# A change to a kernel

A Trainium2 kernel in raw Bass. Each change is traced through the code before it is run; then its result is given, and at the end why.

## The inputs

From the reference program:

~~~python
D_MODEL = 1024
BATCH = 1
SEQ = 256
DEPTH = 1
GRID_W = 64
CTX_LEN = 256
EPS = 1e-6
ROPE_THETA = 10000.0
Q_BLOCK = 128
DIFF_HEADS = 4
DIFF_HEAD_DIM = 64
DIFF_V_DIM = 2 * DIFF_HEAD_DIM
DIFF_WIDTH = DIFF_HEADS * DIFF_V_DIM
DIFF_SCALE = DIFF_HEAD_DIM ** -0.5
MLA_HEADS = 4
MLA_NOPE = 128
MLA_ROPE = 64
MLA_V = 128
MLA_Q_RANK = 256
MLA_KV_RANK = 128
MLA_WIDTH = MLA_HEADS * MLA_V
MLA_SCALE = (MLA_NOPE + MLA_ROPE) ** -0.5
MIX_WIDTH = DIFF_WIDTH + MLA_WIDTH
ROPE_PAIRS = DIFF_HEAD_DIM // 4
IN_SPLITS = (DIFF_HEADS * 2 * DIFF_HEAD_DIM,
             DIFF_HEADS * 2 * DIFF_HEAD_DIM,
             DIFF_HEADS * DIFF_V_DIM,
             MLA_Q_RANK,
             MLA_KV_RANK,
             MLA_ROPE)
IN_COLS = sum(IN_SPLITS)
N_EXPERTS = 32
TOP_K = 4
D_FF = 1024
SWIGLU_LIMIT = 7.0
SWIGLU_ALPHA = 1.702
MOE_BLOCK = 128
PLE_DIM = 256
MIX_WIDTH_2 = D_MODEL
POOL_WIDTH = MIX_WIDTH_2 // 2
POOL_WINDOWS = (2, 4, 8, 16)
N_POOL_GROUPS = len(POOL_WINDOWS)
def setup_inputs(seed=0):
    out = dict(first_inputs(seed))
    for name, value in second_inputs(seed + 1).items():
        if name != "x":
            out[name + "_2"] = value
    return out
def setup_inputs(seed=0):
    import zlib
    import numpy as np
    out = dict(_drawn_inputs(seed))
    spreads = {}
    factors = {'attn_norm_w': 3.856,
     'q_norm_w': 8.0,
     'kv_norm_w': 8.0,
     'lambda_q1': 4.064,
     'lambda_q2': 64.0,
     'lambda_k2': 3.886,
     'subln_w': 12.773,
     'router_b': 26.702,
     'b1': 28.535,
     'b2': 35.641,
     'attn_sinks_2': 5.295,
     'ln1_b_2': 2.892,
     'ln2_b_2': 3.158,
     'b_ple_gate_2': 8.0,
     'ffn_norm_w': 4.26}
    for name, (base, spread) in spreads.items():
        noise = np.random.default_rng([zlib.crc32(name.encode()), seed]).standard_normal(out[name].shape)
        drawn = base * np.exp(spread * noise) if base else spread * noise
        out[name] = __import__('jax').numpy.asarray(drawn.astype(out[name].dtype))
    for name, factor in factors.items():
        out[name] = (out[name] * factor).astype(out[name].dtype)
    return out
~~~

## The kernel

This version passes the check below. Parts that the changes do not touch are left out, as marked.

~~~python
from contextlib import ExitStack
import concourse.bass as bass
from concourse import mybir
F32 = mybir.dt.float32
F32R = mybir.dt.float32r
I32 = mybir.dt.int32
U32 = mybir.dt.uint32
ALU = mybir.AluOpType
ACT = mybir.ActivationFunctionType
AX = mybir.AxisListType.X
P = 128
D = 1024
KD = D // P
T = 256
NT = T // P
EPS = 1e-6
H = 4
DQ, DK, DV, CQ, CKV, KR = 0, 512, 1024, 1536, 1792, 1920
IN_COLS = 1984
Q_RANK, KV_RANK, NOPE, ROPE = 256, 128, 128, 64
DIFF_SCALE = 64 ** -0.5
MLA_SCALE = (NOPE + ROPE) ** -0.5
LAM_INIT = 0.8 - 0.6
KEYS = 2 * T
E = 32
TOP_K = 4
FF = 1024
CAP = 64
ROUNDS = T // CAP
LIMIT = 7.0
ALPHA = 1.702
IN2 = 1280
LN_EPS = 1e-5
DEEPNORM = 2.0 ** 0.25
FF2 = 4096
QH, KVH, HD = 8, 2, 64
SLOPES = [2.0 ** (-8.0 * (h + 1) / QH) for h in range(QH)]
SLOTS = 12
SLOT = 2048
ADA0 = [("ada0", k) for k in range(KD)]
W_IN = [("w_in", k) for k in range(KD)]
MLA = [("w_uq", 0), ("w_ukv", 0)]
ADA12 = [(f"ada{t}", k) for t in (1, 2) for k in range(KD)]
W_OUT = [("w_out", j) for j in range(4)]
FRONT = ADA0 + W_IN + MLA + ADA12 + W_OUT
PAIRS = E // 2
PAIR_BLOCKS = [("w1", k, i) for k in range(4) for i in range(2)] + [("w2", j, i) for j in range(2) for i in range(2)]
PAIR_CHUNKS = 2 * len(PAIR_BLOCKS)
N_FRONT = len(FRONT)
N_MOE = PAIRS * PAIR_CHUNKS
assert PAIR_CHUNKS == 2 * SLOTS
BACK = ([("w_in2", k) for k in range(KD)] + [("w_out2", j) for j in range(4)]
        + [("ff1", 0)] + [c for j in range(15) for c in (("ff1", j + 1), ("ff2", j))] + [("ff2", 15)]
        + [("w_ple", 0)] + [("gate", j) for j in range(4)])
CHUNK = {c: n for n, c in enumerate(FRONT)}
CHUNK.update({c: N_FRONT + N_MOE + n for n, c in enumerate(BACK)})
ROUNDED = 4
BACK_SLOTS = SLOTS - ROUNDED
SPLIT = [c for c in BACK if c[0] != "w_ple"]
N_BEFORE = N_FRONT + N_MOE
FREED_BY_PAIR = [(n % SLOTS, n) for n in range(N_BEFORE - SLOTS, N_BEFORE) if n % SLOTS < BACK_SLOTS]
SLOT_OF, USE_OF, AFTER = {}, {}, {}
# ... lines 63 to 70 left out
SPLIT_FROM = 2
N_PROJ = CHUNK[("w_in", KD - 1)] + 1
# ... lines 73 to 75 left out
FRONT_TILES = (
# ... lines 77 to 82 left out
UNITS = [("d", h, t) for h in range(H) for t in range(NT)] + [("m", h, t) for h in range(H) for t in range(NT)]
def attention_order(n_units):
    order = []
    for i in range(n_units + 2):
        if i < n_units:
            order.append(("score", i))
        if 1 <= i <= n_units:
            order.append(("turn", i - 1))
        if i >= 2:
            order.append(("value", i - 2))
    return order
def skewed_order(n_units):
    order = []
    for i in range(n_units + 3):
        for what, u in (("score", i), ("mix", i - 1), ("turn", i - 2), ("value", i - 3)):
            if 0 <= u < n_units:
                order.append((what, u))
    return order
# ... lines 101 to 107 left out
FRONT_TILES += [f"mixT{j}" for j in range(4)] + [f"wo{t}_{n}" for t in range(NT) for n in range(2)]
FRONT_TILES += [f"hfT0_{j}" for j in range(4)] + ["logits"] + [f"hfT1_{j}" for j in range(4)] + ["rank"]
UNITS2 = [(h, b) for h in range(QH // 2) for b in range(NT)]
BACK_TILES = [f"xT{j}" for j in range(4)] + [f"in{t}_{n}" for t in range(NT) for n in range(3)]
# ... lines 112 to 116 left out
def place_tiles():
    held, at = [0] * 8, {}
    def put(name, bank):
        at[name] = (bank, held[bank])
        held[bank] += 1
    for part in (FRONT_TILES, BACK_TILES):
        for n, name in enumerate(part):
# ... lines 124 to 133 left out
GATE_BANKS, UP_BANKS, GATHER_BANKS, OUT_BANKS = (0, 1), (2, 3), (4, 5), (6, 7)
TURN_BANKS, SHARE_BANK, MIX_BANKS = GATE_BANKS, UP_BANKS[0], GATHER_BANKS
def build(nc, a, out):
    with ExitStack() as ctx:
        address = {}
        def sb(name, shape, dt=F32):
            t = ctx.enter_context(nc.sbuf_tensor(name, shape, dt))
            size = 4
            for n in shape[1:]:
                size *= n
            address[name] = nc.sbuf_base - size
            return t
        def over(name, shape, place, skip=0):
            return nc.alloc_sbuf_tensor_at(name, shape, F32, offset=address[place] + 4 * skip)
        sems, count = {}, {}
        def sem(name):
            if name not in sems:
                sems[name] = ctx.enter_context(nc.semaphore(name))
                count[name] = 0
            return sems[name]
        banks = [ctx.enter_context(nc.psum_tensor(f"bank{i}", [P, 512], F32)) for i in range(8)]
        ring = sb("ring", [P, SLOTS, SLOT])
        ident = sb("ident", [P, P])
        ones = sb("ones", [P, P])
        xc = sb("xc", [P, 4, D])
        xn = sb("xn", [P, 4, D])
        hT = sb("hT", [P, KD, KEYS])
# ... lines 161 to 179 left out
        kr = sb("kr", [P, 4, 2, ROPE])
        dkT = xc[:, 0:2, :].rearrange("p a (h k) -> p (a h) k", h=2)
        dqT = sb("dqT", [P, H, T])
        cqT = cq[:]
# ... lines 184 to 197 left out
        hfT = hT[:, 4:8, :].rearrange("p k (a t) -> p (k a) t", a=2)
        rw = xc[:, 1, 0:KD * E].rearrange("p (k e) -> p k e", k=KD)
        rb = sb("rb", [1, E])
        logit = sb("logit", [P, NT, E])
# ... lines 202 to 232 left out
        final_w, ln1g, ln1b, gf = (bc[:, n, :] for n in range(4))
        ln2g, ln2b = xc[:, 0, :], xc[:, 1, :]
        bands = hT[:, 4:8, :].rearrange("p g (k t) -> p g k t", k=NT)
        w_pool = cq[:].rearrange("p t (g c) -> p (t g) c", g=2)
# ... lines 237 to 239 left out
        b_gate = dv[:, 0:2, :].rearrange("p t c -> p (t c)")
        x2 = xc[:, 2:4, :]
        u_tok, q_tok = dk[:, 0:2, :], dk[:, 2:4, :]
        k_tok = dq[:, 0, :].rearrange("p (t h a c) -> p t h a c", t=NT, h=KVH, a=2)
# ... lines 244 to 255 left out
        b1rows = over("b1rows", [2 * E, 2 * FF], "dv")
        b2rows = over("b2rows", [2 * E, D], "xc")
        w_hi = over("w_hi", [P, ROUNDED, SLOT], "ring", BACK_SLOTS * SLOT)
        w_lo = over("w_lo", [P, BACK_SLOTS, SLOT], "ring")
# ... lines 260 to 272 left out
        def full(name):
            return sem(f"bank_full{tile_at[name][0]}")
        def drained(name):
            return sem(f"bank_drained{tile_at[name][0]}")
        def use(name):
            return tile_at[name][1]
        def bank(name):
            return banks[tile_at[name][0]]
        def claim(pe, name):
            if use(name):
                pe.wait_ge(drained(name), use(name))
            return bank(name)
        def take(eng, name):
            eng.wait_ge(full(name), use(name) + 1)
            return bank(name)
        def wait_read(eng, name):
            eng.wait_ge(drained(name), use(name) + 1)
        def stepper(eng, link):
            def step(ins, name=None, tile=None, wait=True):
                if tile is not None:
                    s, v = drained(tile), use(tile) + 1
                else:
                    s = sem(name or link)
                    count[name or link] += 1
                    v = count[name or link]
                ins.then_inc(s, 1)
                if wait:
                    eng.wait_ge(s, v)
            return step
        def ring_wait(eng, chunk):
            eng.wait_ge(sem(f"landed{SLOT_OF[chunk]}"), 16 * USE_OF[chunk])
        def slot(chunk):
            return ring[:, SLOT_OF[chunk], :]
# ... lines 306 to 319 left out
        def in_hi(k):
            n = k - SPLIT_FROM
            return in_hi_a[:, n, 0:IN_COLS] if n < SLOTS - KD else in_hi_b[:, n - (SLOTS - KD), 0:IN_COLS]
        def splits_at(j):
            return [SPLIT.index(c) for c in (("ff1", j + 2), ("ff2", j + 1)) if c in SPLIT]
        def width(kind):
            return IN2 if kind == "w_in2" else SLOT
        def round_weights(act, n):
            chunk = SPLIT[n]
            if n >= ROUNDED:
                used_wait(act, SPLIT[n - ROUNDED])
            ring_wait(act, chunk)
            w = width(chunk[0])
            act.activation(w_hi[:, n % ROUNDED, 0:w].bitcast(F32R), slot(chunk)[:, 0:w], ACT.Copy)\
                .then_inc(sem("w_rounded"), 1)
        def rest_of_weights(dve, n):
            chunk = SPLIT[n]
            w = width(chunk[0])
            dve.wait_ge(sem("w_rounded"), n + 1)
            dve.tensor_tensor(w_lo[:, SLOT_OF[chunk], 0:w].bitcast(F32R), slot(chunk)[:, 0:w],
                              w_hi[:, n % ROUNDED, 0:w], ALU.subtract).then_inc(sem("w_split"), 1)
        def split_weights(pe, chunk):
            n = SPLIT.index(chunk)
            pe.wait_ge(sem("w_split"), n + 1)
            return (w_hi[:, n % ROUNDED, :].bitcast(F32R), w_lo[:, SLOT_OF[chunk], :].bitcast(F32R))
# ... lines 345 to 364 left out
        def load_chunk(sp, chunk):
            src, cols, parts = source(*chunk)
            dst = slot(chunk)[:, cols]
            if parts:
                dst = dst.rearrange("p (k n) -> p k n", k=parts)
            b = CHUNK[chunk] - N_BEFORE
            if b >= BACK_SLOTS:
                used_wait(sp, BACK[b - BACK_SLOTS])
            elif AFTER[chunk] > 0:
                sp.wait_ge(sem("ring_freed"), AFTER[chunk])
            sp.dma_start(dst, src).then_inc(sem(f"landed{SLOT_OF[chunk]}"), 16)
        def max_no(u, c):
            return sum(2 if k == "d" else 1 for k, _, _ in UNITS[:u]) + c + 1
        MAIN, OVER = "", "over_"
        def moe(name, which):
            return sem(which + name)
        def mine(i):
            return slice(CAP * i, CAP * i + CAP)
        def freed_by(n, i, which):
            return n * PAIR_CHUNKS + ((N_FRONT if which == MAIN else SLOTS) + i + 1)
        def block_slot(i):
            return (N_FRONT + 2 * i) % SLOTS
        def by_twos(x, turned=False):
            if turned:
                return x.rearrange("p (k r s) -> p k r s", k=2, r=2)
            return x.rearrange("p (k s r) -> p k r s", k=2, r=2)
        def by_fours(x):
            return x.rearrange("p (s r) -> p r s", r=4)
        def load_most(eng):
            wait_read(eng, "rank")
            return eng.value_load(most_i[0:1, 0:1], min_val=0, max_val=T)
        def pair_loads(sp, n, pair, which):
            for i, (kind, k, second) in enumerate(PAIR_BLOCKS):
                expert = pair * 2 + second
                if kind == "w1":
                    src = a["w1"][0, expert, k * 2 * P:(k + 1) * 2 * P, :].rearrange("(p r) n -> p (r n)", p=P)
                else:
                    src = a["w2"][0, expert, k * 4 * P:(k + 1) * 4 * P, :].rearrange("(p r) n -> p (r n)", p=P)
                s = block_slot(i)
                sp.wait_ge(moe("ring_freed", which),
                           n * PAIR_CHUNKS + ((N_FRONT if which == MAIN else SLOTS) + 2 * i + 2 - SLOTS))
                sp.dma_start(ring[:, s:s + 2, :].rearrange("p a n -> p (a n)"), src)\
                    .then_inc(moe(f"block_landed{s // 2}", which), 16)
        def sp_overflow(sp):
            count_ = load_most(sp)
            with sp.If(count_ > CAP):
                sp.wait_ge(sem("ring_freed"), N_FRONT + N_MOE)
                for r in range(1, ROUNDS):
                    with sp.If(count_ > r * CAP):
                        with sp.Fori(0, PAIRS) as pair:
                            pair_loads(sp, pair + (r - 1) * PAIRS, pair, OVER)
                        sp.wait_ge(moe("ring_freed", OVER), SLOTS + r * N_MOE)
        def block_landed(pe, n, i, which):
            pe.wait_ge(moe(f"block_landed{block_slot(i) // 2}", which), (n * 2 + (2 * i // SLOTS + 1)) * 16)
        def rows_of(i, rows):
            s = block_slot(i)
            return ring[:, s:s + 2, :].rearrange("p a n -> p (a n)").rearrange("p (r n) -> p r n", r=rows)
        def gather(pe, n, which, y_read):
            pe.wait_ge(moe("sel_ready", which), n + 1)
            if y_read is not None:
                pe.wait_ge(moe("y_added", which), y_read)
            for k in range(KD):
                for t in range(NT):
                    m = pe.matmul(banks[GATHER_BANKS[k // 4]][:, k % 4 * P:(k % 4 + 1) * P], hf[:, t, k * P:(k + 1) * P],
                                  sel[:, t, :], start=t == 0, stop=t == 1, skip_group_check=True)
            m.then_inc(moe("xt_full", which), 1)
        def hidden(pe, n, which):
            pe.wait_ge(moe("xt_read", which), n + 1)
            for k in range(KD):
# ... lines 434 to 437 left out
                for q, bank_no in enumerate(GATE_BANKS + UP_BANKS):
                    for i in range(2):
                        m = pe.matmul(banks[bank_no][mine(i), :], gathered[:, k, mine(i)],
                                      rows_of(at + i, 2)[:, k % 2, q * 512:(q + 1) * 512],
                                      start=k == 0, stop=k == KD - 1, skip_group_check=True)
                    if k == KD - 1 and q == 1:
                        m.then_inc(moe("gate_full", which), 1)
                if k % 2 == 1:
                    m.then_inc(moe("ring_freed", which), 4)
                if k == 5:
                    pe.wait_ge(sem("bias_split"), 2)
                    pe.wait_ge(moe("selg_ready", which), n + 1)
                    for q, bank_no in enumerate(GATE_BANKS + UP_BANKS):
                        m = pe.matmul(banks[bank_no][:], pick[:].bitcast(F32R),
                                      b1rows[:, q * 512:(q + 1) * 512].bitcast(F32R),
                                      start=False, stop=False, skip_group_check=True)
        def pe_rest(pe, n, which, ahead):
            for half in range(2):
                pe.wait_ge(moe("gated", which), n * 2 + (half + 1))
                for j in range(4):
                    m = pe.transpose(banks[TURN_BANKS[half]][:, j * P:(j + 1) * P],
                                     act_rows[:, half * 4 + j, :], ident[:])
                m.then_inc(moe("turned", which), 1)
                if half == 0:
                    pe.wait_ge(moe("selg_ready", which), n + 1)
                    for t in range(NT):
                        m = pe.transpose(banks[SHARE_BANK][:, t * P:(t + 1) * P], selg[:, t, :], ident[:])
                    m.then_inc(moe("share_full", which), 1)
            for j in range(2):
# ... lines 467 to 469 left out
                for c in range(2):
                    for r in range(4):
                        for i in range(2):
                            k = 4 * j + r
                            m = pe.matmul(banks[OUT_BANKS[c]][mine(i), :], actT[:, k, mine(i)],
                                          rows_of(8 + 2 * j + i, 4)[:, r, c * 512:(c + 1) * 512],
                                          start=k == 0, stop=k == KD - 1, skip_group_check=True)
                    if j == 1 and c == 0:
                        m.then_inc(moe("out_half", which), 1)
                m.then_inc(moe("ring_freed", which), 4)
                if j == 0:
                    for c in range(2):
                        pe.matmul(banks[OUT_BANKS[c]][:], pick[:].bitcast(F32R),
                                  b2rows[:, c * 512:(c + 1) * 512].bitcast(F32R),
                                  start=False, stop=False, skip_group_check=True)
            pe.wait_ge(moe("share_read", which), n + 1)
            pe.wait_ge(moe("xt_read", which), n + (1 + ahead))
            for q in range(4):
# ... lines 488 to 492 left out
                pe.matmul(banks[MIX_BANKS[c]][:], selgT[:, t * P:(t + 1) * P], out2[:, c * 512:(c + 1) * 512],
                          start=True, stop=True, skip_group_check=True).then_inc(moe("mixed", which), 1)
        def gather_out(act, n, which):
            act.wait_ge(moe("xt_full", which), n + 1)
            for j in range(2):
                m = act.activation(gathered[:, 4 * j:4 * j + 4, :],
                                   banks[GATHER_BANKS[j]][:].rearrange("p (k s) -> p k s", k=4), ACT.Copy)
            m.then_inc(moe("xt_read", which), 1)
        def sigmoids(act, n, which):
            for half in range(2):
                cols = slice(half * 512, half * 512 + 512)
                act.wait_ge(moe("gate_clipped", which), n * 2 + (half + 1))
                act.activation(sg[:, cols], gs[:, cols], ACT.Sigmoid, scale=ALPHA).then_inc(moe("sigmoid", which), 1)
        def act_rest(act, n, which):
            for half in range(2):
                act.wait_ge(moe("turned", which), n * 2 + (half + 1))
                act.activation(actT[:, 4 * half:4 * half + 4, :],
                               banks[TURN_BANKS[half]][:].rearrange("p (j s) -> p j s", j=4), ACT.Copy)\
                    .then_inc(moe("act_read", which), 1)
            act.wait_ge(moe("share_full", which), n + 1)
            act.activation(selgT, banks[SHARE_BANK][:, 0:T], ACT.Copy).then_inc(moe("share_read", which), 1)
        def select(dve, n, pair, which):
            for t in range(NT):
                for i in range(2):
                    m = dve.tensor_scalar(sel[:, t, mine(i)], iota_s, slots[:, t, bass.ds(pair * 2 + i, 1)], None,
                                          ALU.is_equal)
            m.then_inc(moe("sel_ready", which), 1)
# ... lines 520 to 561 left out
        def _(sp):
            sp.dma_start(xc[:, 0:2, :], a["ctx"][0].rearrange("(t p) d -> p t d", p=P)).then_inc(sem("ctx_in"), 16)
            sp.dma_start(xc[:, 2:4, :], a["x"][0].rearrange("(t p) d -> p t d", p=P)).then_inc(sem("x_in"), 16)
            for chunk in FRONT:
                load_chunk(sp, chunk)
# ... lines 567 to 578 left out
        def _(pool):
            step = stepper(pool, "pool_link")
            step(pool.memset(ident[:], 0.0))
            step(pool.affine_select(out=ident[:], in_=ident[:], compare_op=ALU.not_equal, fill=1.0, base=0,
                                    pattern=[[-1, P]], channel_multiplier=1), "consts")
            step(pool.memset(ones[:], 1.0), "consts")
# ... lines 585 to 620 left out
        def _(act):
            step = stepper(act, "act_link")
            def load(dst, src, name, inc=16):
                act.dma_start(dst, src).then_inc(sem(name), 16)
# ... lines 625 to 634 left out
            for t in range(4):
                if t == 2:
                    act.wait_ge(sem("x_in"), 16)
                step(act.activation(sq[:], xc[:, t, :], ACT.Square, accum_out=stat[:, t:t + 1]), "ss_done")
            act.wait_ge(sem("ms_done"), 1)
            step(act.activation(stat[:, 8:12], stat[:, 4:8], ACT.Sqrt), "root_done")
# ... lines 641 to 706 left out
            act.wait_ge(sem("x1_done"), 2)
            step(act.activation(xn[:, 0, :], xc[:, 2, :], ACT.Square, accum_out=stat[:, 0:1]), "ss2_done")
            act.wait_ge(sem("ms_done"), 4)
            step(act.activation(stat[:, 4:5], stat[:, 2:3], ACT.Sqrt), "root_done")
            def feed_forward_turned(t):
                for j in range(4):
                    b = take(act, f"hfT{t}_{j}")
                    step(act.activation(hfT[:, 2 * j:2 * j + 2, t * P:(t + 1) * P],
                                        b[:, 0:2 * P].rearrange("p (k t) -> p k t", k=2), ACT.Copy), tile=f"hfT{t}_{j}")
            feed_forward_turned(0)
            for n in range(2):
                act.wait_ge(sem("x1_done"), 3 + n)
                step(act.activation(xn[:, 0, 0:512], xc[:, 3, n * 512:n * 512 + 512], ACT.Square,
                                    accum_out=stat[:, 8 + n:9 + n]), "ss2_done")
            act.wait_ge(sem("ms_done"), 5)
# ... lines 722 to 744 left out
            def preload_sqrt():
                step(act.activation(stat[:, 56:57], stat[:, 4:5], ACT.Sqrt))
# ... lines 747 to 751 left out
            def transposed(name, dst, k, scale=1.0):
                b = take(act, name)
                step(act.activation(dst, b[:].rearrange("p (k t) -> p k t", k=k), ACT.Copy, scale=scale), tile=name)
            def rounded(name, dst, k=2):
                b = take(act, name)
                step(act.activation(dst.bitcast(F32R), b[:].rearrange("p (k t) -> p k t", k=k), ACT.Copy), "tile_rounded",
                     wait=False)
# ... lines 759 to 825 left out
        def _(dve):
            step = stepper(dve, "dve_link")
            V = nc.vector
# ... lines 829 to 837 left out
            for t in range(4):
                step(V.tensor_scalar(xn[:, t, :], xc[:, t, :], stat[:, 12 + t:13 + t], None, ALU.mult), "xn_done",
                     wait=t == 3)
            step(V.tensor_copy(vecT[:], take(dve, "vecT")[:, 0:16]), tile="vecT")
# ... lines 842 to 851 left out
            def modulate(k):
                wait_read(dve, f"hT{k}")
                for i in (1, 0):
                    at = hT[:, k, 0:T] if i else hT[:, k, T:KEYS]
                    step(V.tensor_scalar(at, at, scol[:, i, k:k + 1], modT[:, i, k:k + 1], ALU.mult, ALU.add),
                         "hT_done", wait=False)
# ... lines 858 to 942 left out
            for what, u in skewed_order(len(UNITS)):
                kind, h, t = UNITS[u]
                if what == "score":
                    for c in range(2 if kind == "d" else 1):
                        b = take(dve, f"s{u}_{c}")
                        step(V.tensor_reduce(psum_sum[:, u, c:c + 1], b[:], AX, ALU.max, negate=True), "neg_max")
                elif what == "value":
                    b = take(dve, f"av{u}")
# ... lines 951 to 1002 left out
            for t in range(NT):
                for n in range(2):
                    cols = slice(n * 512, n * 512 + 512)
                    b = take(dve, f"wo{t}_{n}")
                    step(V.tensor_tensor(sq[:, 0:512], b[:], bc[:, 0, cols], ALU.mult), tile=f"wo{t}_{n}")
                    step(V.tensor_tensor(xc[:, 2 + t, cols], xc[:, 2 + t, cols], sq[:, 0:512], ALU.add), "x1_done")
                dve.wait_ge(sem("ss2_done"), 2 * t + 1)
                if t:
# ... lines 1011 to 1014 left out
                for n in range(2):
                    cols = slice(n * 512, n * 512 + 512)
                    step(V.scalar_tensor_tensor(out=sq[:, 0:512], in0=xc[:, 2 + t, cols], scalar=stat[:, 6 + t:7 + t],
                                                in1=bc[:, 2, cols], op0=ALU.mult, op1=ALU.mult))
                    step(V.tensor_tensor(by_twos(hf[:, t, cols], True), by_twos(sq[:, 0:512]), by_twos(bc[:, 1, cols]),
                                         ALU.add), "hf_done")
            dve.wait_ge(sem("iota_done"), 1)
# ... lines 1022 to 1040 left out
            step(V.tensor_reduce(gates[:, :, 0:E], hot.rearrange("p t k e -> p t e k"), AX, ALU.add))
            b = take(dve, "rank")
            step(V.scalar_tensor_tensor(out=slots[:, :, 0:E], in0=b[:, 0:NT * E].rearrange("p (t e) -> p t e", t=NT),
                                        scalar=1.0, in1=chosen[:], op0=ALU.add, op1=ALU.mult))
            step(V.tensor_scalar(slots[:, :, 0:E], slots[:, :, 0:E], -1.0, None, ALU.add))
            step(V.tensor_reduce(most[:, 0:1], b[:, 2 * E:3 * E], AX, ALU.max))
            step(V.tensor_copy(most_i[:], most[:, 0:1]), tile="rank")
            dve.sem_inc(moe("y_added", MAIN), 1)
            dve.sem_inc(moe("y_added", OVER), 1)
# ... lines 1050 to 1083 left out
            def rest_of(name, dst, hi, k=2):
                b = take(dve, name)
                count["rests"] = count.get("rests", 0) + 1
                dve.wait_ge(sem("tile_rounded"), count["rests"])
                step(V.tensor_tensor(dst.bitcast(F32R), b[:].rearrange("p (k t) -> p k t", k=k), hi, ALU.subtract),
                     tile=name)
# ... lines 1090 to 1198 left out
        def _(pe):
            def mm(out_, lhsT, rhs, first, last):
                return pe.matmul(out_, lhsT, rhs, start=first, stop=last, skip_group_check=True)
            def mm3(out_, lhsT, rhs, first, last):
                (ah, al), (bh, bl) = lhsT, rhs
                mm(out_, ah, bh, first, False)
                mm(out_, ah, bl, False, False)
                return mm(out_, al, bh, False, last)
            freed = sem("ring_freed")
            pe.wait_ge(sem("consts"), 4)
            pe.wait_ge(sem("silu_done"), 1)
            b = claim(pe, "cT")
            pe.transpose(b[:, 0:16], small[0:16, :], ident[0:16, 0:16]).then_inc(full("cT"), 1)
            def ada(t, ks=range(KD)):
                name = f"ada{t}"
                b = claim(pe, name) if ks[0] == 0 else bank(name)
                for k in ks:
                    n = (name, k)
                    ring_wait(pe, n)
                    for q in range(4):
                        m = mm(b[32 * q:32 * q + 32, :], cT[:, k, :], slot(n)[:, q * 512:(q + 1) * 512],
                               k == 0, k == KD - 1)
                    if k < KD - 1:
# ... lines 1222 to 1227 left out
            pe.wait_ge(sem("xn_done"), 4)
            for k in range(KD):
                b = claim(pe, f"hT{k}")
                for t in range(4):
                    m = pe.transpose(b[:, t * P:(t + 1) * P], xn[:, t, k * P:(k + 1) * P], ident[:])
                m.then_inc(full(f"hT{k}"), 1)
            ada(0, range(0, 4))
            pe.wait_ge(sem("vec_in"), 16 * 5)
            b = claim(pe, "vecT")
            pe.transpose(b[:, 0:16], small[32:48, :], ident[32:48, 32:48]).then_inc(full("vecT"), 1)
            ada(0, range(4, KD))
            wait_read(pe, "ada0")
            b = claim(pe, "modT")
            for blk in range(4):
                m = pe.transpose(b[:, blk * P:(blk + 1) * P], mrows[:, 0, blk * P:(blk + 1) * P], ident[:])
            m.then_inc(full("modT"), 1)
            def proj(b, t, c, k):
                lo = 512 * c if c < 3 else (CKV if t < 2 else CQ)
                hi = 512 * (c + 1) if c < 3 else IN_COLS
                out_ = b[:, 0:hi - lo]
                if k < SPLIT_FROM:
                    return mm(out_, hT[:, k, t * P:(t + 1) * P], slot(("w_in", k))[:, lo:hi], k == 0, False)
                w = (in_hi(k)[:, lo:hi], in_lo[k][:, lo:hi])
                return mm3(out_, [v[:, k, t * P:(t + 1) * P].bitcast(F32R) for v in (tok_hi, tok_lo)],
                           [v.bitcast(F32R) for v in w], False, k == KD - 1)
            of_ctx = {(t, c): claim(pe, f"proj{t}_{c}") for t in range(2) for c in (1, 2, 3)}
            for k in range(KD):
                if k < SPLIT_FROM:
                    ring_wait(pe, ("w_in", k))
                    pe.wait_ge(sem("hT_done"), 2 * k + 2)
                else:
                    pe.wait_ge(sem("in_split"), 2 * (k - SPLIT_FROM) + 2)
                for (t, c), b in of_ctx.items():
                    m = proj(b, t, c, k)
                    if k == KD - 1:
                        m.then_inc(full(f"proj{t}_{c}"), 1)
            for t, c in [(2, 3), (3, 3)] + [(t, c) for t in (2, 3) for c in range(3)]:
                b = claim(pe, f"proj{t}_{c}")
                for k in range(KD):
                    m = proj(b, t, c, k)
                m.then_inc(full(f"proj{t}_{c}"), 1)
            pe.wait_ge(full("proj3_2"), use("proj3_2") + 1)
            pe.sem_inc(freed, KD)
            wait_read(pe, "proj0_1")
            wait_read(pe, "proj1_1")
            wait_read(pe, "proj2_1")
            wait_read(pe, "proj3_1")
            for h in range(H):
                b = claim(pe, f"dkT{h}")
                for t in range(4):
                    m = pe.transpose(b[:, t * P:(t + 1) * P], dk[:, t, h * P:(h + 1) * P], ident[:])
                m.then_inc(full(f"dkT{h}"), 1)
            wait_read(pe, "proj2_0")
            wait_read(pe, "proj3_0")
            for j in range(2):
                b = claim(pe, f"dqT{j}")
                for hh in range(2):
                    for t in range(NT):
                        h = 2 * j + hh
                        m = pe.transpose(b[:, hh * T + t * P:hh * T + (t + 1) * P], dq[:, t, h * P:(h + 1) * P], ident[:])
                m.then_inc(full(f"dqT{j}"), 1)
            pe.wait_ge(sem("lat_done"), 6)
            b = claim(pe, "ckvT")
            for t in range(4):
                m = pe.transpose(b[:, t * P:(t + 1) * P], ckv[:, t, :], ident[:])
            m.then_inc(full("ckvT"), 1)
            pe.wait_ge(sem("kr_done"), 4)
            b = claim(pe, "krT")
            for t in range(4):
                m = pe.transpose(b[:, t * P:(t + 1) * P], kr[:, t, :, :].rearrange("p a c -> p (a c)"), ident[:])
            m.then_inc(full("krT"), 1)
            b = claim(pe, "cqT")
            for k in range(2):
                for t in range(NT):
                    m = pe.transpose(b[:, k * T + t * P:k * T + (t + 1) * P], cq[:, t, k * P:(k + 1) * P], ident[:])
            m.then_inc(full("cqT"), 1)
            nq = ("w_uq", 0)
            ring_wait(pe, nq)
            wq = slot(nq)[:, 0:2 * 768].rearrange("p (k h c) -> p k h c", k=2, h=H)
            wait_read(pe, "cqT")
            b = claim(pe, "qrope")
            for t in range(NT):
                for k in range(2):
                    m = mm(b[:, t * 256:(t + 1) * 256], cqT[:, k, t * P:(t + 1) * P], wq[:, k, :, NOPE:NOPE + ROPE],
                           k == 0, k == 1)
            m.then_inc(full("qrope"), 1)
            for j in range(2):
                b = claim(pe, f"qnope{j}")
                for hh in range(2):
                    for k in range(2):
                        m = mm(b[:, hh * T:(hh + 1) * T], wq[:, k, 2 * j + hh, 0:NOPE], cqT[:, k, :], k == 0, k == 1)
                m.then_inc(full(f"qnope{j}"), 1)
            pe.wait_ge(full("qnope1"), use("qnope1") + 1)
            pe.sem_inc(freed, 1)
            nk = ("w_ukv", 0)
            ring_wait(pe, nk)
            wkv = slot(nk)[:, 0:1024].rearrange("p (h c) -> p h c", h=H)
            wait_read(pe, "ckvT")
            for h in range(H):
                b = claim(pe, f"knope{h}")
                mm(b[:], wkv[:, h, 0:NOPE], ckvT, True, True).then_inc(full(f"knope{h}"), 1)
            for t in range(4):
                b = claim(pe, f"mv{t}")
                m = mm(b[:], ckvT[:, t * P:(t + 1) * P], wkv[:, :, NOPE:2 * NOPE], True, True)
                m.then_inc(full(f"mv{t}"), 1)
            pe.wait_ge(full("mv3"), use("mv3") + 1)
            pe.sem_inc(freed, 1)
            wait_read(pe, "qrope")
            b = claim(pe, "qrT")
            for j in range(2):
                for t in range(NT):
                    m = pe.transpose(b[:, j * T + t * P:j * T + (t + 1) * P], qr[:, t, j * P:(j + 1) * P], ident[:])
            m.then_inc(full("qrT"), 1)
            for what, u in skewed_order(len(UNITS)):
                kind, h, t = UNITS[u]
                if what == "score" and kind == "d":
                    if u == 0:
                        for x in ("dkT3", "dqT1", "proj3_2", "proj2_2", "proj1_2", "proj0_2"):
                            wait_read(pe, x)
                    for c in range(2):
                        b = claim(pe, f"s{u}_{c}")
                        rows = slice(64 * c, 64 * c + 64)
                        mm(b[:], dqT[rows, h, t * P:(t + 1) * P], dkT[rows, h, :], True, True)\
                            .then_inc(full(f"s{u}_{c}"), 1)
                elif what == "score":
                    if UNITS[u - 1][0] == "d":
                        for x in ("knope3", "qnope1", "krT", "qrT", "mv3"):
                            wait_read(pe, x)
                    b = claim(pe, f"s{u}_0")
                    rows = slice(64 * (h % 2), 64 * (h % 2) + 64)
                    mm(b[:], qnT[:, h, t * P:(t + 1) * P], knT[:, h, :], True, False)
                    mm(b[:], qrT[rows, h // 2, t * P:(t + 1) * P], krT[rows, :], False, True)\
                        .then_inc(full(f"s{u}_0"), 1)
                elif what == "turn":
                    pe.wait_ge(sem("pmix_done"), u + 1)
                    b = claim(pe, f"pT{u}")
                    for n in range(4):
                        m = pe.transpose(b[:, n * P:(n + 1) * P], prob[:, u % 2, 0, n * P:(n + 1) * P], ident[:])
                    m.then_inc(full(f"pT{u}"), 1)
                elif what == "value":
                    wait_read(pe, f"pT{u}")
                    b = claim(pe, f"av{u}")
                    vals = dv if kind == "d" else mv
                    for n in range(4):
                        m = mm(b[:, 0:P], probT[:, u % 2, n * P:(n + 1) * P], vals[:, n, h * P:(h + 1) * P],
                               n == 0, n == 3)
                    m.then_inc(full(f"av{u}"), 1)
                if what == "value" and u == 3:
                    ada(1)
                    ada(2)
                    wait_read(pe, "ada1")
                    wait_read(pe, "ada2")
                    for n, (third, q) in enumerate(((1, 0), (1, 1), (1, 2), (1, 3), (2, 0), (2, 1), (2, 2), (2, 3))):
                        b = claim(pe, f"bc{n}")
                        mm(b[:], ones[32 * q:32 * q + 1, :], mrows[32 * q:32 * q + 1, third, :], True, True)\
                            .then_inc(full(f"bc{n}"), 1)
            for j in range(4):
                if j == 0:
                    pe.wait_ge(sem("sub_done"), NT)
                elif j >= 2:
                    for u in range(8 + 4 * (j - 2), 12 + 4 * (j - 2)):
                        wait_read(pe, f"av{u}")
                b = claim(pe, f"mixT{j}")
                for kk in range(2):
                    for t in range(NT):
                        k = 2 * j + kk
                        m = pe.transpose(b[:, kk * T + t * P:kk * T + (t + 1) * P], o[:, t, k * P:(k + 1) * P], ident[:])
                m.then_inc(full(f"mixT{j}"), 1)
            bw = {(t, n): claim(pe, f"wo{t}_{n}") for t in range(NT) for n in range(2)}
            for t in range(NT):
                for j in range(4):
                    n_ = ("w_out", j)
                    if t == 0:
                        ring_wait(pe, n_)
                        wait_read(pe, f"mixT{j}")
                    w = slot(n_).rearrange("p (k n) -> p k n", k=2)
                    for n in range(2):
                        for kk in range(2):
                            k = 2 * j + kk
                            m = mm(bw[t, n][:], mixT[:, k, t * P:(t + 1) * P], w[:, kk, n * 512:(n + 1) * 512],
                                   k == 0, k == KD - 1)
                        if j == 3:
                            m.then_inc(full(f"wo{t}_{n}"), 1)
                        elif t == 1 and n == 1:
                            m.then_inc(freed, 1)
            for t in range(NT):
                for j in range(4):
                    pe.wait_ge(sem("hf_done"), 2 * t + 1 + j // 2)
                    b = claim(pe, f"hfT{t}_{j}")
                    for kk in range(2):
                        k = 2 * j + kk
                        m = pe.transpose(b[:, kk * P:(kk + 1) * P], hf[:, t, k * P:(k + 1) * P], ident[:])
                    m.then_inc(full(f"hfT{t}_{j}"), 1)
                if t == 0:
                    pe.wait_ge(full("wo1_1"), use("wo1_1") + 1)
                    pe.sem_inc(freed, 1)
                    pe.wait_ge(sem("router_in"), 32)
                    b_logits = claim(pe, "logits")
                for k in range(KD):
                    if k % 2 == 0:
                        wait_read(pe, f"hfT{t}_{k // 2}")
                    mm(b_logits[:, t * E:(t + 1) * E], hfT[:, k, t * P:(t + 1) * P], rw[:, k, :], k == 0, False)
                m = mm(b_logits[:, t * E:(t + 1) * E], ones[0:1, :], rb[:], False, True)
            m.then_inc(full("logits"), 1)
            pe.wait_ge(sem("chosen_done"), 1)
            pe.wait_ge(sem("below_done"), 1)
            b = claim(pe, "rank")
            mm(b[:, 0:E], below, chosen[:, 0, :], True, True)
            mm(b[:, E:2 * E], ones[:], chosen[:, 0, :], True, False)
            mm(b[:, E:2 * E], below, chosen[:, 1, :], False, True)
            mm(b[:, 2 * E:3 * E], ones[:], chosen[:, 0, :], True, False)
            mm(b[:, 2 * E:3 * E], ones[:], chosen[:, 1, :], False, True).then_inc(full("rank"), 1)
            for name in FRONT_TILES[-8:]:
                wait_read(pe, name)
            gather(pe, 0, MAIN, None)
            with pe.Fori(0, PAIRS) as pair:
                hidden(pe, pair, MAIN)
                gather(pe, pair + 1, MAIN, pair * 4 + 1)
                pe_rest(pe, pair, MAIN, 1)
            pe.wait_ge(moe("y_added", MAIN), 4 * PAIRS + 1)
            most_pe = load_most(pe)
            pe.sem_inc(moe("ring_freed", OVER), SLOTS)
            with pe.If(most_pe > CAP):
                with pe.Fori(1, ROUNDS) as r:
                    with pe.If(most_pe > r * CAP):
                        with pe.Fori(0, PAIRS) as pair:
                            n = (r - 1) * PAIRS + pair
                            gather(pe, n, OVER, n * 4 + 1)
                            hidden(pe, n, OVER)
                            pe_rest(pe, n, OVER, 0)
                            pe.wait_ge(moe("y_added", OVER), 4 * n + 5)
            pe.wait_ge(moe("mixed", MAIN), 4 * PAIRS)
            pe.sem_inc(sem("moe_used"), 1)
            def turn_tokens(name, src, ready, by_tile=True):
                for j in range(4):
                    pe.wait_ge(sem(ready), NT + 1 + j // 2 if by_tile else NT * (1 + j // 2))
                    b = claim(pe, f"{name}{j}")
                    for kk in range(2):
                        for t in range(NT):
                            k = 2 * j + kk
                            m = pe.transpose(b[:, kk * T + t * P:kk * T + (t + 1) * P], src[:, t, k * P:(k + 1) * P], ident[:])
                    m.then_inc(full(f"{name}{j}"), 1)
            turn_tokens("xT", x2, "x2_done", False)
            parts = [(0, 512), (512, 1024), (1024, 1280)]
            bi = {(t, n): claim(pe, f"in{t}_{n}") for t in range(NT) for n in range(3)}
            for k in range(KD):
                w = split_weights(pe, ("w_in2", k))
                wait_read(pe, f"xT{k // 2}")
                for t in range(NT):
                    for n, (lo, hi) in enumerate(parts):
                        m = mm3(bi[t, n][:, 0:hi - lo], [v[:, k, t * P:(t + 1) * P].bitcast(F32R) for v in (x_hi, x_lo)],
                                [v[:, lo:hi] for v in w], k == 0, k == KD - 1)
                        if k == KD - 1:
                            m.then_inc(full(f"in{t}_{n}"), 1)
                if k < KD - 1:
                    m.then_inc(freed, 1)
            wait_read(pe, "in1_2")
            pe.sem_inc(freed, 1)
            wait_read(pe, "in0_2")
            b = claim(pe, "kT")
            for h in range(KVH):
                for t in range(NT):
                    m = pe.transpose(b[:, h * T + t * P:h * T + (t + 1) * P],
                                     k_tok[:, t, h].rearrange("p a c -> p (a c)"), ident[:])
            m.then_inc(full("kT"), 1)
            wait_read(pe, "in0_1")
            wait_read(pe, "in1_1")
            for j in range(2):
                b = claim(pe, f"qT{j}")
                for i in range(2):
                    for t in range(NT):
                        k = 2 * j + i
                        m = pe.transpose(b[:, i * T + t * P:i * T + (t + 1) * P], q_tok[:, t, k * P:(k + 1) * P], ident[:])
                m.then_inc(full(f"qT{j}"), 1)
            wait_read(pe, "in0_0")
            wait_read(pe, "in1_0")
            pe.wait_ge(sem("mix_in"), 80)
            for j in range(2):
                b = claim(pe, f"pd{j}")
                for i in range(2):
                    g = 2 * j + i
                    for t in range(NT):
                        m = mm(b[:, i * T:(i + 1) * T], u_tok[:, t, g * P:(g + 1) * P], bands[:, g, t, :], t == 0, t == 1)
                m.then_inc(full(f"pd{j}"), 1)
            for j in range(2):
                wait_read(pe, f"pd{j}")
                b = claim(pe, f"py{j}")
                for i in range(2):
                    g = 2 * j + i
                    m = mm(b[:, i * T:(i + 1) * T], w_pool[:, g, :], pool_dT[:, g, :], True, True)
                m.then_inc(full(f"py{j}"), 1)
            wait_read(pe, "kT")
            wait_read(pe, "qT1")
            for what, u in attention_order(len(UNITS2)):
                h, blk = UNITS2[u]
                w = (blk + 1) * P
                if what == "score":
                    for i in range(2):
                        b = claim(pe, f"sw{u}_{i}")
                        rows = slice(HD * i, HD * i + HD)
                        mm(b[:, 0:w], q2T[rows, h, blk * P:(blk + 1) * P], k2T[rows, h // 2, 0:w], True, True)\
                            .then_inc(full(f"sw{u}_{i}"), 1)
                elif what == "turn":
                    pe.wait_ge(sem("exp2_done"), u + 1)
                    b = claim(pe, f"tw{u}")
                    for n in range(2 * (blk + 1)):
                        m = pe.transpose(b[:, n * P:(n + 1) * P], prob2[:, u % 2, n * P:(n + 1) * P], ident[:])
                    m.then_inc(full(f"tw{u}"), 1)
                else:
                    wait_read(pe, f"tw{u}")
                    b = claim(pe, f"vw{u}")
                    kv = (h // 2) * HD
                    for i in range(2):
                        for n in range(blk + 1):
                            m = mm(b[:, i * HD:(i + 1) * HD], prob2T[u % 2][:, i * w + n * P:i * w + (n + 1) * P],
                                   v_tok[:, n, kv:kv + HD], n == 0, n == blk)
                    m.then_inc(full(f"vw{u}"), 1)
            for j in range(2):
                for u in range(4 * j, 4 * j + 4):
                    wait_read(pe, f"vw{u}")
                b = claim(pe, f"oT{j}")
                for i in range(2):
                    for t in range(NT):
                        k = 2 * j + i
                        m = pe.transpose(b[:, i * T + t * P:i * T + (t + 1) * P], o2[:, t, k * P:(k + 1) * P], ident[:])
                m.then_inc(full(f"oT{j}"), 1)
            def by_pairs(kind, tiles, src, ready, by_tile=False):
                bw = {(t, n): claim(pe, f"{tiles}{t}_{n}") for t in range(NT) for n in range(2)}
                order = ([(t, n, j) for t in range(NT) for n in range(2) for j in range(4)] if by_tile else
                         [(t, n, j) for t in range(NT) for j in range(4) for n in range(2)])
                for t, n, j in order:
                    if t == 0 and n == 0:
                        for name in ready(j):
                            wait_read(pe, name)
                    w = [v.rearrange("p (k n) -> p k n", k=2) for v in split_weights(pe, (kind, j))]
                    for kk in range(2):
                        k = 2 * j + kk
                        m = mm3(bw[t, n][:], [v[:, k, t * P:(t + 1) * P].bitcast(F32R) for v in src],
                                [v[:, kk, n * 512:(n + 1) * 512] for v in w], k == 0, k == KD - 1)
                    if j == 3:
                        m.then_inc(full(f"{tiles}{t}_{n}"), 1)
                    elif t == 1 and n == 1:
                        m.then_inc(freed, 1)
            by_pairs("w_out2", "wo2", (x_hi, x_lo), lambda j: [["py0"], ["py1"], ["oT0"], ["oT1"]][j])
            b = claim(pe, "plT")
            for k in range(2):
                for t in range(NT):
                    m = pe.transpose(b[:, k * T + t * P:k * T + (t + 1) * P], p_tok[:, t, k * P:(k + 1) * P], ident[:])
            m.then_inc(full("plT"), 1)
            turn_tokens("h1T", x2, "h1_done")
            sums = {(t, c): claim(pe, f"wide{t}_{c}") for t in range(NT) for c in range(2)}
            def wide_part(j):
                if j == 0:
                    for i in range(4):
                        wait_read(pe, f"h1T{i}")
                w = [v.rearrange("p (k n) -> p k n", k=KD) for v in split_weights(pe, ("ff1", j))]
                b = claim(pe, f"part{j}")
                for i in range(2):
                    for k in range(KD):
                        m = mm3(b[:, i * T:(i + 1) * T], [v[:, k, i * P:(i + 1) * P] for v in w],
                                [v[:, k, :].bitcast(F32R) for v in (x_hi, h_lo)], k == 0, k == KD - 1)
                m.then_inc(full(f"part{j}"), 1)
            def wide_sum(j):
                pe.wait_ge(sem("wide_done"), j + 1)
                w = [v.rearrange("p (k n) -> p k n", k=2) for v in split_weights(pe, ("ff2", j))]
                for t in range(NT):
                    for c in range(2):
                        for kk in range(2):
                            at = kk * T + t * P
                            m = mm3(sums[t, c][:], [v[:, j % 2, at:at + P].bitcast(F32R) for v in (wide_hi, wide_lo)],
                                    [v[:, kk, c * 512:(c + 1) * 512] for v in w], j == 0 and kk == 0, j == 15 and kk == 1)
                        if j == 15:
                            m.then_inc(full(f"wide{t}_{c}"), 1)
                        elif t == 1 and c == 1:
                            m.then_inc(sem("wide_used"), 1)
            wide_part(0)
            for j in range(16):
                if j < 15:
                    wide_part(j + 1)
                wide_sum(j)
            ring_wait(pe, ("w_ple", 0))
            wait_read(pe, "plT")
            w = slot(("w_ple", 0)).rearrange("p (k n) -> p k n", k=2)
            for t in range(NT):
                for c in range(2):
                    b = claim(pe, f"ple{t}_{c}")
                    for k in range(2):
                        m = mm(b[:], pT[:, k, t * P:(t + 1) * P], w[:, k, c * 512:(c + 1) * 512], k == 0, k == 1)
                    m.then_inc(full(f"ple{t}_{c}"), 1)
            turn_tokens("h2T", x2, "h2_done")
            by_pairs("gate", "gate", (x_hi, h_lo), lambda j: [f"h2T{j}"], by_tile=True)
INPUTS = [
    "x", "c", "ctx", "c_ctx", "w_ada", "b_ada", "attn_norm_w", "w_in", "q_norm_w", "kv_norm_w", "w_uq", "w_ukv",
    "lambda_q1", "lambda_k1", "lambda_q2", "lambda_k2", "subln_w", "w_out", "ffn_norm_w", "router_w", "router_b",
    "w1", "b1", "w2", "b2", "final_norm_w", "p_2", "w_in_2", "w_pool_2", "pool_scale_2", "attn_sinks_2", "w_out_2",
    "ln1_g_2", "ln1_b_2", "w_ff1_2", "w_ff2_2", "ln2_g_2", "ln2_b_2", "w_ple_2", "w_ple_gate_2", "b_ple_gate_2",
]
def shape_tables():
# ... lines 1626 to 1628 left out
    col = np.tile(np.arange(grid_w, dtype=np.float32), T // grid_w)
# ... lines 1630 to 1647 left out
def kernel(**inputs):
# ... lines 1649 to 1654 left out
    for name in INPUTS + list(tables):
        v = np.ascontiguousarray(inputs[name] if name in inputs else tables[name])
        arrays[f"in_{name}"] = v
        args[name] = nc.dram_tensor(f"in_{name}", v.shape, mybir.dt.from_np(v.dtype), kind="ExternalInput").ap()
    out = nc.dram_tensor("out", (1, T, D), F32, kind="ExternalOutput").ap()
# ... lines 1660 to 1662 left out
~~~

## The check

Each version is built for the chip and then run in the instruction-level simulator with its race detector on. The run must end, and the outputs must be finite and agree with the reference within bounds. A version can fail by a data race, a semaphore race, a deadlock, NaN or inf, wrong values, a read of memory that it has not written, or a refusal by the build. The simulator fills memory that was never written with NaN and refuses most reads of bytes that still belong to an earlier tile.

## Change 1, to the kernel above

~~~diff
--- before.py
+++ after.py
@@ -1410,6 +1410,9 @@
                             m.then_inc(full(f"wo{t}_{n}"), 1)
                         elif t == 1 and n == 1:
                             m.then_inc(freed, 1)
+            def keep_running(b, n):
+                for _ in range(n):
+                    mm(b[:, T:2 * T], ident[:], xc[:, 2, 0:T], True, True)
             for t in range(NT):
                 for j in range(4):
                     pe.wait_ge(sem("hf_done"), 2 * t + 1 + j // 2)
@@ -1428,15 +1431,19 @@
                         wait_read(pe, f"hfT{t}_{k // 2}")
                     mm(b_logits[:, t * E:(t + 1) * E], hfT[:, k, t * P:(t + 1) * P], rw[:, k, :], k == 0, False)
                 m = mm(b_logits[:, t * E:(t + 1) * E], ones[0:1, :], rb[:], False, True)
+                if t == 0:
+                    keep_running(b_logits, 5)
             m.then_inc(full("logits"), 1)
+            b = claim(pe, "rank")
+            keep_running(b, 5)
             pe.wait_ge(sem("chosen_done"), 1)
             pe.wait_ge(sem("below_done"), 1)
-            b = claim(pe, "rank")
             mm(b[:, 0:E], below, chosen[:, 0, :], True, True)
             mm(b[:, E:2 * E], ones[:], chosen[:, 0, :], True, False)
             mm(b[:, E:2 * E], below, chosen[:, 1, :], False, True)
             mm(b[:, 2 * E:3 * E], ones[:], chosen[:, 0, :], True, False)
             mm(b[:, 2 * E:3 * E], ones[:], chosen[:, 1, :], False, True).then_inc(full("rank"), 1)
+            keep_running(b, 3)
             for name in FRONT_TILES[-8:]:
                 wait_read(pe, name)
             gather(pe, 0, MAIN, None)
~~~

### Trace

1. The hunks, in order.
- Hunk 1 adds `keep_running(b, n)`: n matmuls of `ident[:]` by `xc[:, 2, 0:T]` into `b[:, T:2 * T]`, columns 256 to 511 of a bank, all 128 partitions, start and stop both True, no increment.
- Hunk 2a calls it 5 times on `b_logits` after the t = 0 logits.
- Hunk 2b moves `claim(pe, "rank")` above the waits on `chosen_done` and `below_done`, and adds 5 calls on that bank.
- Hunk 2c adds 3 calls on the rank bank after the matmul that carries `.then_inc(full("rank"), 1)`.

2. Operands of the new matmul. `ident` is [128,128] fp32 and `xc[:, 2, 0:256]` is [128,256] fp32. The output is 256 fp32 columns inside one 2 KiB bank. Neither input is bitcast to F32R, so both match the plain fp32 matmuls around them. The shapes and memories are legal.

3. Who writes `xc[:, 2, 0:256]` before the first read? DVE does, with `step(V.tensor_tensor(xc[:, 2 + t, cols], xc[:, 2 + t, cols], sq[:, 0:512], ALU.add), "x1_done")` at t = 0, n = 0. Later DVE steps produce `hf_done`, and each step waits on its own semaphore. PE has passed `hf_done` >= 2 by the end of the t = 0 transposes (2*0+1+3//2 = 2), so the values are final. At t = 1 the writes go to `xc[:, 3, ...]`. `b2rows` overlays `xc` from offset 0 for 1024 floats, which is `xc[:, 0, :]`, and `rw` lies in `xc[:, 1, ...]`. Some DVE lines after this are left out, so a later write to `xc[:, 2]` is not judged.

4. Hunk 2a: does start=True spoil the logits? The t = 0 group, columns 0 to 31, closed with `stop` before the call. The start clears the written bits of the whole bank but not its data. The t = 1 group, columns 32 to 63, opens with its own start at k == 0. Both sums survive.
Could DVE be reading this bank? `full("logits")` is raised by `m`, the final t = 1 matmul. The five extra writes precede it on PE, and matmuls complete in program order. No reader is released early.

5. Hunk 2b: could the earlier claim deadlock? `claim` waits only on `drained` for earlier tiles of the rank bank. Those tiles (the placement is left out) precede rank in `FRONT_TILES`, and their readers are released by fills PE has already issued, up to `full("logits")` just above. None needs rank itself. If logits shared the bank, its drain would follow `full("logits")`, already issued. The wait can be met, and the five writes land after every earlier reader of that bank.
Do they harm the sums? The group at `b[:, 0:E]` starts afresh, as do `b[:, E:2 * E]` and `b[:, 2 * E:3 * E]`; each finishes before another start clears the bits. Columns 0 to 95 are disjoint from 256 to 511.

6. Hunk 2c: what orders its three writes against the reader of rank? The last real matmul ends `.then_inc(full("rank"), 1)`. DVE then runs `b = take(dve, "rank")`, which is `eng.wait_ge(full(name), use(name) + 1)`, and reads `b[:, 0:NT * E]`, later `b[:, 2 * E:3 * E]`. `drained("rank")` comes only with `V.tensor_copy(most_i[:], most[:, 0:1])`, marked `tile="rank"`.
On PE, `keep_running(b, 3)` follows immediately, with no wait in between. The next wait is `wait_read(pe, name)` in the `FRONT_TILES[-8:]` loop, after the three writes. From the moment `full("rank")` rises, the PE writes and the DVE reads of this bank are therefore unordered.

7. Do the disjoint columns save it? PE writes 256 to 511 and DVE reads 0 to 95, so no byte overlaps. The Trainium skill's PSUM page says that a TensorE write and a VectorE read of one bank and 32-partition quadrant collide even on disjoint columns, and calls for guarding by bank. Both accesses here span all 128 partitions, so all four quadrants are shared.
Can timing separate them? DVE has its own work after `chosen_done` (partly left out, then the `gates` reduce), so it may arrive late. That is chance: no semaphore makes DVE wait for the third extra matmul, whose completion increments nothing.

8. Remaining places. `gather(pe, 0, MAIN, None)` comes after `wait_read` of rank and after the extra matmuls on the same queue, so the first MoE writes are unaffected. Semaphore totals do not change, because `keep_running` increments nothing. The result columns stay correct arithmetically, so wrong values would only follow from the collision.

9. Weighing. Hunks 1, 2a and 2b close. Hunk 2c leaves three PE writes in the rank bank unordered with DVE's reads of that bank, because `full("rank")` is raised before them and `drained("rank")` is awaited only after them. The forecast is a PSUM bank conflict reported as a data race; the remaining doubt is that the bytes are disjoint and DVE may reach its read late.

Verdict before the run: it fails with a data race (chance of passing: 17 in 100).

### Result

The version failed with a data race.

~~~text
PsumBankConflict: PSUM bank conflict (core 0): DVE READ(bank2) and the earlier PE WRITE(bank2) both use PSUM bank 2, partitions 0-31, and nothing orders them: the earlier instruction is PE instruction #742 and engine DVE is only synchronized with PE instructions through #739.
Prior Instruction I-4204 :  PE Matmult out=[dt.float32@bank2_set+256:[[512, 128], [1, 256]]] in=[dt.float32@xc_set+2048:[[4096, 128], [1, 256]], dt.float32@ident_set:[[128, 128], [1, 128]]] start_tensor_calc=True stop_tensor_calc=True tile_size=(128, 128) tile_position=(0, 0) 
Current Instruction I-2300 : DVE TensorScalarPtr wait:S[bank_full2]>=17 out=[dt.float32@slots_set:[[68, 128], [34, 2], [1, 32]]] in=[dt.float32@bank2_set:[[512, 128], [1, 64]], 1, dt.float32@chosen_set:[[64, 128], [1, 64]]] op0=AluOpType.add reverse0=False op1=AluOpType.mult reverse1=False apply_transpose=False is_tensor_scalar_addr=False is_scalar_tensor_tensor=True is_tensor_tensor_scan=False negate_second_output=False  update:S[dve_link]++1
~~~

## Trying a fix

Step 6 found this fault: `keep_running(b, 3)` follows the increment of `full("rank")`. DVE's wait, `bank_full2` >= 17, covers PE only through #739; #742 is the third extra matmul, into columns 256 to 511. All extra writes must precede the fill.

~~~diff
--- before.py
+++ after.py
@@ -1442,7 +1442,7 @@
             mm(b[:, E:2 * E], ones[:], chosen[:, 0, :], True, False)
             mm(b[:, E:2 * E], below, chosen[:, 1, :], False, True)
+            keep_running(b, 3)
             mm(b[:, 2 * E:3 * E], ones[:], chosen[:, 0, :], True, False)
             mm(b[:, 2 * E:3 * E], ones[:], chosen[:, 1, :], False, True).then_inc(full("rank"), 1)
-            keep_running(b, 3)
             for name in FRONT_TILES[-8:]:
                 wait_read(pe, name)
~~~

The three extra matmuls now complete before the one that raises `full("rank")`, so DVE's existing wait covers their bank writes and their reads of `xc[:, 2, 0:T]`. Their starts clear written bits only after two groups have closed; the last group then starts afresh. No count changes. Left-out placement or a left-out write to `xc` could still hide a fault in the two earlier calls, but their fills or claims order them, so the risk is small. Chance of passing: 92 in 100.

The patched version passed the check.

The run confirms that the patched order passes the check; the patched version was not run on a chip. It cures the fault by putting the extra writes under the wait that DVE already has. It gives up running them beside DVE's read of the rank bank. "All extra writes must precede the fill" is too strong: a bank with no pending reader would also do. The two earlier calls were not tested alone.

## Why change 1 failed

The rule that decides goes by bank and 32-partition quadrant, whichever columns are used; it is in the Trainium skill's PSUM page. Before the change the matmul that signals rank was PE's last write to that bank before `wait_read`, so DVE read it undisturbed. On a chip, accesses that overlap in time raise `PSUM_COLLISION` and mostly give the reader wrong data. Whether they would overlap was not measured.

The trace in hindsight. The forecast was right. Step 6 decided it: "From the moment `full("rank")` rises, the PE writes and the DVE reads of this bank are therefore unordered." Step 7 rightly held that the disjoint columns do not help.

The result settles step 9's doubt: a late arrival of DVE does not satisfy the checker. The patched version moved three matmuls and nothing else, and it passed.

Step 5 rested on the placement of the earlier tiles, which is left out, and step 3 on DVE lines left out. Step 4 considered a DVE read of the logits; that line is not printed.

To carry over. When filler matmuls are added after the matmul that signals a PSUM tile full, check that no reader is pending on the bank and 32-partition quadrants that they write. Otherwise make them wait for that reader, or issue them before that signal. Disjoint columns of the same bank and quadrant do not separate TensorE from VectorE.
